# A change to a kernel

A Trainium2 kernel in raw Bass. Each change is traced through the code before it is run; then its result is given, and at the end why.

## The inputs

From the reference program:

~~~python
D_MODEL = 1024
BATCH = 1
SEQ = 256
DEPTH = 1
HEAD_DIM = 64
N_HEADS_MOBA = 8
N_HEADS_SB = 8
D_MOBA = N_HEADS_MOBA * HEAD_DIM
D_SB = N_HEADS_SB * HEAD_DIM
MOBA_BLOCK = 256
MOBA_TOP_K = 3
Q_CHUNK = 128
ROPE_THETA = 500000.0
ROPE_DIM = HEAD_DIM // 4
D_FF = 2816
FFN_RES = 0.5
EPS = 1e-6
D_IN = 3 * D_MOBA + 3 * D_SB + 2 * D_MODEL
NEG = -1e30
N_HEADS_FOX = 8
N_HEADS_DSA = 8
N_IDX_HEADS = 8
IDX_DIM = 64
TOPK_MAX = 256
Q_BLOCK = 128
N_BUCKETS = 32
MAX_DISTANCE = 128
NEG_INF = -1e30
FOX_W = N_HEADS_FOX * HEAD_DIM
DSA_W = N_HEADS_DSA * HEAD_DIM
IDX_Q_W = N_IDX_HEADS * IDX_DIM
IN_SPLITS = (FOX_W, FOX_W, FOX_W, N_HEADS_FOX,
             DSA_W, HEAD_DIM, HEAD_DIM,
             IDX_Q_W, IDX_DIM, N_IDX_HEADS,
             D_MODEL, D_MODEL)
IN_WIDTH = 3 * FOX_W + N_HEADS_FOX + DSA_W + 2 * HEAD_DIM + IDX_Q_W + IDX_DIM + N_IDX_HEADS + 2 * D_MODEL
_drawn_inputs = setup_inputs
def setup_inputs(seed=0):
    out = dict(first_inputs(seed))
    for name, value in second_inputs(seed + 1).items():
        if name != "x":
            out[name + "_2"] = value
    return out
def setup_inputs(seed=0):
    import zlib
    import numpy as np
    out = dict(_drawn_inputs(seed))
    spreads = {}
    factors = {'b_gate': 8.0,
     'ffn1_norm_2': 4.404,
     'mix_norm_2': 3.404,
     'b_forget_2': 41.151,
     'fox_q_norm_2': 8.0,
     'fox_k_norm_2': 8.0,
     'dsa_q_norm_2': 8.0,
     'dsa_k_norm_2': 8.0,
     'ffn2_norm_2': 7.235,
     'rel_bias_2': 3.108}
    for name, (base, spread) in spreads.items():
        noise = np.random.default_rng([zlib.crc32(name.encode()), seed]).standard_normal(out[name].shape)
        drawn = base * np.exp(spread * noise) if base else spread * noise
        out[name] = __import__('jax').numpy.asarray(drawn.astype(out[name].dtype))
    for name, factor in factors.items():
        out[name] = (out[name] * factor).astype(out[name].dtype)
    return out
~~~

## The kernel

This version passes the check below. Parts that the changes do not touch are left out, as marked.

~~~python
from contextlib import ExitStack
import concourse.bass as bass
from concourse import mybir
F32 = mybir.dt.float32
F32R = mybir.dt.float32r
I32 = mybir.dt.int32
ALU = mybir.AluOpType
ACT = mybir.ActivationFunctionType
AX_X = mybir.AxisListType.X
P = 128
SEQ = 256
DM = 1024
FF = 2816
HD = 64
NH = 8
HW = NH * HD
# ... lines 17 to 23 left out
TOPK = min(256, SEQ // 4)
# ... lines 25 to 64 left out
def items_of(b):
    if b == 0:
        out = [(10, "TR", ("qa", 0)), (11, "TR", ("ka", 0)), (12, "TR", ("qa", 1)), (14, "TR", ("ka", 1))]
        out += [(t, "SM", ("moba", h)) for h, t in enumerate((13, 15, 16, 17, 19, 20, 21, 22))]
        out += [(18, "TR", ("qb", 0)), (23, "TR", ("kb", 0)), (24, "TR", ("qb", 1)), (26, "TR", ("kb", 1))]
        out += [(t, "SB", ("sb", h)) for h, t in enumerate((25, 27, 28, 30, 31, 33, 34, 36))]
    else:
        out = [(6, "TR", ("iq", 0)), (7, "TR", ("iq", 1)), (9, "TR", ("ik", 0)), (12, "CU", ())]
        out += [(t, "IX", h) for h, t in enumerate((10, 10, 11, 11, 12, 13, 13, 14))]
        out += [(16, "TR", ("fq", 0)), (17, "TR", ("dk", 0)), (18, "TR", ("fq", 1))]
        out += [(19, "TR", ("fk", 0)), (20, "TR", ("fk", 1))]
        out += [(t, "SM", ("fox", h)) for h, t in enumerate((21, 22, 23, 24, 25, 26, 27, 28))]
        out += [(29, "TR", ("dq", 0)), (30, "TR", ("dq", 1))]
# ... lines 78 to 81 left out
STACKED = ("qa", "kb", "iq", "fq", "dq")
def halves_of(it):
    kind, h = it.what if it.kind != "IX" else ("idx", it.what)
    return {"moba": [("qa", h // 4), ("ka", h // 4)], "sb": [("qb", h // 4), ("kb", h // 4)],
            "fox": [("fq", h // 4), ("fk", h // 4)], "dsa": [("dq", h // 4), ("dk", 0)],
            "idx": [("iq", h // 4), ("ik", 0)]}[kind]
def plan():
    items, i, m, reads = {0: [], 1: []}, 0, 0, {"a": 0, "d": 0}
    ix = softs = sbs = trs = 0
    flat = []
    for b in (0, 1):
        for slot, kind, what in items_of(b):
            it = Item()
            it.b, it.slot, it.kind, it.what, it.i, it.m = b, slot, kind, what, i, m
# ... lines 96 to 98 left out
            it.read = reads[it.reader]
# ... lines 100 to 102 left out
            if kind == "TR":
                it.trs = trs
                trs += 1
# ... lines 106 to 117 left out
ITEMS, FLAT = plan()
HEADS = [it for it in FLAT if it.kind in ("SM", "SB")]
SM_AT = dict(soft=1, exp=2, inv=2, scale=3, turn=3, out=4, norm=5)
# ... lines 121 to 124 left out
def build(nc, a, out):
    ctx = ExitStack()
    with ctx:
# ... lines 128 to 131 left out
        banks = ctx.enter_context(nc.psum_tensor("banks", [P, 8, NB], F32))
        bank = [banks[:, i, :] for i in range(8)]
# ... lines 134 to 174 left out
        dk_twice = mb("dk_twice", [P, SEQ], F32R)
        dk_rest = mb("dk_rest", [P, 2, SEQ], F32R)
        dk_rows = mb("dk_rows", [P, TT, 2 * HD])
        ik_twice, ik_rest = twice[1][:, 0, :], rest[1][:, 0:2, :]
        dv = mb("dv", [P, TT, HD])
# ... lines 180 to 182 left out
        hg = mb("hg", [P, 4])
# ... lines 184 to 279 left out
        qk_hi = sem("qk_hi")
        zeroed = sem("zeroed")
# ... lines 282 to 286 left out
        read_d = sem("read_d")
# ... lines 288 to 380 left out
        def scale_of(name):
            return {"qa": HD ** -0.5, "qb": HD ** -0.5, "ka": 1.0, "kb": 1.0, "iq": 1.0,
                    "fq": hg[:, 0:1], "fk": hg[:, 1:2], "dq": hg[:, 2:3]}[name]
        def norm_part(k):
            return slice(0, 18) if k == 0 else slice(18, 34)
        def branch_of(it):
            return 0 if it.what[0] in ("moba", "fox") else 1
# ... lines 388 to 391 left out
        def rsqrt(eng, link, who, dst, src, n, mean):
            v, y, t = (z[:, 0:n] for z in newton[who])
            y0 = guess[who][:, 0:n]
            link(eng.tensor_scalar(v, src, mean, EPS, ALU.mult, ALU.add))
            link(eng.tensor_scalar(y0, v.bitcast(I32), -0.5, float(0x5F3759DF), ALU.mult, ALU.add))
            link(eng.tensor_scalar(v, v, -0.5, None, ALU.mult))
            y0 = y0.bitcast(F32)
            for k in range(3):
                y1 = dst if k == 2 else y
# ... lines 401 to 411 left out
        def head_norm(eng, link, src, n):
            tmp = gate[:, :, 3 * NB:3 * NB + n * HD]
            link(eng.tensor_tensor(tmp, src, src, ALU.mult))
            w, rows4 = HD, tmp.rearrange("p t (h d) -> p t h d", d=HD)
# ... lines 416 to 420 left out
            link(rsqrt(eng, link, 1, hss_p[:, 0:TT * n], hss_p[:, 0:TT * n], TT * n, 1.0 / HD))
            for tt in range(TT):
                ins = eng.tensor_tensor(src[:, tt, :].rearrange("p (h d) -> p h d", d=HD),
                                        src[:, tt, :].rearrange("p (h d) -> p h d", d=HD),
                                        hss_p[:, tt * n:(tt + 1) * n].rearrange("p (h o) -> p h o", o=1)
                                        .to_broadcast([P, n, HD]), ALU.mult)
# ... lines 427 to 430 left out
        def _(sp):
            def load_x(n):
                c = slice(n * NB, (n + 1) * NB)
# ... lines 434 to 437 left out
            def put(u, dst, src, signal=None):
                sp.dma_start(dst, src).then_inc(signal or raw_in[u % RAWS], 16)
# ... lines 440 to 497 left out
        def _(pool):
            def zero_rest():
                for odd, r in ((0, slice(HD, P)), (1, slice(0, HD))):
                    for half in range(2):
                        pool.memset(rest[half][r, odd:4:2, :].bitcast(F32), 0.0)
                    ins = pool.memset(dk_rest[r, odd, :].bitcast(F32), 0.0)
# ... lines 504 to 518 left out
            for m in range(1, 7):
# ... lines 520 to 537 left out
                if m == 5:
# ... lines 539 to 543 left out
                    for k, name in enumerate(("fox_q_norm_2", "fox_k_norm_2", "dsa_q_norm_2", "dsa_k_norm_2")):
                        for r in range(2):
                            pool.dma_start(hg[r * HD:(r + 1) * HD, k:k + 1],
                                           a[name].rearrange("(d o) -> d o", o=1)).then_inc(mix_in, 16)
                    pool.dma_start(bfor, a["b_forget_2"].partition_broadcast(P)).then_inc(mix_in, 16)
            cu = [it for it in ITEMS[1] if it.kind == "CU"][0]
            pool.wait_ge(read_a, cu.read)
# ... lines 551 to 574 left out
            dsa = [it for it in HEADS if it.b == 1 and it.what[0] == "dsa"]
            for h in range(NH):
                if h >= 2:
                    pool.wait_ge(read_d, dsa[h - 2].read)
# ... lines 579 to 581 left out
        def _(act):
# ... lines 583 to 587 left out
            def split_hi(u):
# ... lines 589 to 592 left out
                act.activation(w_hi[u % SLOTS][:, 0:n], raw[u % RAWS][:, 0:n], ACT.Copy).then_inc(hi_done, 1)
            def turned_hi(ph, qs):
                for q in qs:
                    tt, n = quarters(ph)[q]
                    act.wait_ge(x_turned, 4 * PREP_OF[ph] + q + 1)
                    act.activation(xT_hi[:, 4 * n:4 * n + 4, tt * P:(tt + 1) * P],
                                   bank[turn_banks(ph)[q]][:].rearrange("p (k t) -> p k t", k=4),
                                   ACT.Copy).then_inc(xT_hi_done, 1)
            def first_x_hi(j):
                act.wait_ge(x_turned, j + 1)
                for i in range(2):
                    k = 2 * j + i
                    ins = act.activation(xT_hi[:, k, :], bank[4 + j][:, i * SEQ:(i + 1) * SEQ], ACT.Copy,
                                         scale=gain_cols[:, k:k + 1])
# ... lines 607 to 624 left out
            def first_silu(ph):
                for tt in range(TT):
# ... lines 627 to 631 left out
                    act.activation(gsil[tt], bank[tt][:, 0:CH], ACT.Silu,
                                   scale=rstd[:, 2 * g + tt:2 * g + tt + 1]).then_inc(silu_done, 1)
            def first_hidden_hi(ph):
                act.wait_ge(h_turned, FIRST_OF[ph] + 1)
                act.activation(hT_hi[:, 0:2, :], bank[2].rearrange("p (k t) -> p k t", k=2), ACT.Copy).then_inc(hT_hi_done, 1)
            def rstd_rows_in(ph):
                act.wait_ge(rows_mm, FFN_OF[ph] + 1)
                act.activation(rstd_rows, bank[3][:, 0:SEQ], ACT.Copy).then_inc(rows_copied, 1)
            def low(ph, c, p):
# ... lines 641 to 650 left out
                act.activation(low_part, banks[:, b:b + 2, SEQ:NB], ACT.Copy).then_inc(low_copied, 1)
# ... lines 652 to 656 left out
            def pair_round(ph, c, p):
                n = pairs_before(ph, c) + p
                act.wait_ge(pair_h, n + 1)
                act.activation(hT_hi[:, 2 * c + p, :], pair_rows[p][:, 0, :], ACT.Copy).then_inc(pair_hi, 1)
            def ffn(ph):
                u0 = BASE[ph]
                if ph == "F0":
                    act.wait_ge(gain_copied, 1)
                    for u in range(2):
# ... lines 666 to 668 left out
                        else:
                            act.wait_ge(first_half[1], 16)
                            act.activation(gate_half(w_hi[1]), gate_half(raw[1]), ACT.Copy).then_inc(first_half_hi[1], 1)
# ... lines 672 to 674 left out
                        act.activation(up_half(w_hi[u]), up_half(raw[u]), ACT.Copy).then_inc(hi_done, 1)
# ... lines 676 to 705 left out
                for s in range(NCH + 1, NCH + 6):
                    for u in next_units(ph, s):
                        split_hi(u)
                    if ph == "F0" and s == NCH + 1:
                        act.wait_ge(vrow_mm, 1)
                        act.activation(lag_rows, bank[1][0:NH, 0:SC], ACT.Copy).then_inc(vrow_sb, 1)
# ... lines 712 to 715 left out
            def mixer(b):
# ... lines 717 to 722 left out
                def r(tt):
                    return rstd[:, 2 * g + tt:2 * g + tt + 1]
                def evac(j, tts=(0, 1)):
                    def mv(dst, src, last=False):
                        ins = act.activation(dst, src, ACT.Copy, scale=r(tt))
                        if last:
                            ins.then_inc(evac_act, 1)
                    if j == 0:
                        act.wait_ge(rstd_done, g + 1)
                    for tt in tts:
                        src = bank[2 * (j % 2) + tt]
                        wait_chunk(act, ph, j, tt)
                        if b == 0:
                            if j in (2, 5):
                                mv((v_a, v_b)[j // 3][:, tt, :], src[:], True)
                            else:
                                c0 = HW * (j % 3)
                                mv(xg[:, tt, c0:c0 + HW], src[:], True)
                        elif j == 1:
                            mv(lgf[:, 8 * tt:8 * tt + 8], src[:, 0:8])
                            mv(dk_rows[:, tt, 0:HD], src[:, 8:72])
                            mv(dv[:, tt, :], src[:, 72:136])
                            mv(xg[:, tt, 640:704], src[:, 136:200])
                            mv(xg[:, tt, 704:768], src[:, 136:200])
                            mv(ifw[:, 8 * tt:8 * tt + 8], src[:, 200:208], True)
                        elif j == 4:
                            mv(v_a[:, tt, :], src[:], True)
                        else:
                            c0 = {0: 0, 2: 0, 3: 512, 5: 0}[j]
                            mv(xg[:, tt, c0:c0 + HW], src[:], True)
                def gate_rows(j):
                    fox = [it for it in HEADS if it.what[0] == "fox"]
                    if j < 8:
                        act.wait_ge(read_d, fox[3].read)
                    for tt in range(TT):
                        wait_chunk(act, ph, j, tt)
                        act.activation(gate[:, tt, (j - 6) * NB:(j - 5) * NB], bank[2 * (j % 2) + tt][:], ACT.Copy,
                                       scale=r(tt)).then_inc(gated, 1)
                def sum_rows(it):
                    act.wait_ge(scored, it.i + 1)
                    act.activation(ncum[:, 0:P], bank[4 + it.i % 2][0:NH, 0:P], ACT.Copy, scale=-1.0)
                    act.activation(ncum[:, P:SC], bank[4 + it.i % 2][0:NH, 0:SEQ], ACT.Copy, scale=-1.0).then_inc(read_a, 1)
                def turn(it):
                    name, half = it.what
# ... lines 767 to 787 stand in the diff
                        act.wait_ge(head_out if HEADS[it.m - 2].kind == "SB" else turned, it.m - 1)
                    k = 2 * (it.m % 8)
                    s, e = score[it.m % 2], prob[it.m % 2]
                    act.activation(e[:, 0:P], s[:, 0:P], ACT.Exp, bias=rowmin[:, k:k + 1], scale=-1.0,
                                   accum_out=rowsum[:, k:k + 1])
                    act.activation(e[:, P:SC], s[:, P:SC], ACT.Exp, bias=rowmin[:, k + 1:k + 2], scale=-1.0,
                                   accum_out=rowsum[:, k + 1:k + 2]).then_inc(exped, 1)
                def scale_probs(it):
                    k, e = 2 * (it.m % 8), prob[it.m % 2]
                    act.wait_ge(inverted, it.softs + 1)
                    act.activation(e[:, 0:P], e[:, 0:P], ACT.Copy, scale=rowinv[:, k:k + 1])
                    act.activation(e[:, P:SC], e[:, P:SC], ACT.Copy, scale=rowinv[:, k + 1:k + 2]).then_inc(scaled_a, 1)
                def finish_pair(it):
                    act.wait_ge(head_out, it.m + 1)
                    act.activation(y_cols[branch_of(it)][:, it.what[1] // 2, :], head_bank(it)[:, 0:SEQ], ACT.Copy)\
                        .then_inc(head_read, 2)
                def square_heads(k):
                    act.wait_ge(evac_act, 18 + 2 * k)
                    if k:
                        act.wait_ge(heads_summed, 1)
                    act.activation(head_squares, xg[:, :, k * HW:(k + 1) * HW], ACT.Square).then_inc(heads_squared, 1)
                def guess_heads(k):
                    act.wait_ge(heads_meaned, k + 1)
                    c = norm_part(k)
                    link(act.activation(head_guess[:, c], head_means[:, c], ACT.Ln))
                    act.activation(head_guess[:, c], head_guess[:, c], ACT.Exp, scale=-0.5).then_inc(heads_guessed, 1)
                def copy_turned(it):
                    act.wait_ge(turned, it.m + 1)
                    if it.m >= 2:
                        act.wait_ge(head_out, it.m - 1)
                    act.activation(probT[it.m % 2][:], head_bank(it)[:, 0:SC], ACT.Copy).then_inc(copied, 1)
                def sb_softplus(it):
                    act.wait_ge(clamped, it.sbs + 1)
                    t = soft[it.m % 2]
                    link(act.activation(t[:], t[:], ACT.Exp))
                    act.activation(t[:], t[:], ACT.Ln, bias=1.0).then_inc(softplus, 1)
                def sb_weights(it):
                    act.wait_ge(weighed, it.sbs + 1)
                    e = weights_of(it)
                    act.activation(e[:], e[:], ACT.Exp).then_inc(w_done, 1)
                def relu(it):
                    act.wait_ge(scored, it.i + 1)
                    if it.ix >= 2:
                        act.wait_ge(indexed, it.ix - 1)
                    act.activation(soft[it.ix % 2][:], bank[4 + it.i % 2][:, 0:SC], ACT.Relu,
                                   scale=HD ** -0.5).then_inc(read_a, 1)
                def y_round(br, n):
# ... lines 835 to 840 left out
                    k = slice(2 * n, 2 * n + 2)
                    act.activation(yT_hi[br][:, k, :], y_cols[br][:, k, :], ACT.Copy).then_inc(y_hi, 1)
                for slot in range(LAST_SLOT):
                    j, q = divmod(slot, 4)
                    for it in ITEMS[b]:
                        if it.kind == "SM" and slot - it.slot == SM_AT["out"]:
                            copy_turned(it)
                    for it in ITEMS[b]:
# ... lines 849 to 855 left out
                    for it in ITEMS[b]:
                        if it.kind == "SM" and it.what[0] == "fox" and slot - it.slot == SM_AT["scale"]:
                            scale_probs(it)
                    for it in ITEMS[b]:
                        if it.kind == "SM" and slot - it.slot == SM_AT["exp"]:
                            exps(it)
                    if b == 1 and slot == 10:
                        act.wait_ge(logf, 1)
                        link(act.activation(lgt, lgt, ACT.Exp, scale=-1.0))
                        act.activation(lgt, lgt, ACT.Ln, bias=1.0).then_inc(lnf, 1)
                    for it in ITEMS[b]:
# ... lines 867 to 870 left out
                        if slot - it.slot == 1 and it.kind == "TR":
# ... lines 872 to 880 left out
                    for it in ITEMS[b]:
# ... lines 882 to 888 left out
                    if b == 0 and slot == 13:
                        act.wait_ge(tri_in, 16)
                        act.activation(tri_r[:, P:2 * P], ones, ACT.Copy)
                        act.activation(tri_r[:, 0:P], tri_ge, ACT.Copy).then_inc(tri_done, 1)
# ... lines 893 to 904 left out
                for q, (tt, n) in enumerate(Q_MIX):
                    act.wait_ge(m_turned, 4 * b + q + 1)
                    act.activation(xT_hi[:, 4 * n:4 * n + 4, tt * P:(tt + 1) * P],
                                   bank[4 + q][:].rearrange("p (k t) -> p k t", k=4), ACT.Copy).then_inc(mT_hi, 1)
# ... lines 909 to 921 left out
        def _(dve):
# ... lines 923 to 932 left out
            def residual(ph, q):
# ... lines 934 to 936 left out
                c = slice(n * NB, (n + 1) * NB)
# ... lines 938 to 944 left out
            def turned_lo(ph, q):
                tt, n = quarters(ph)[q]
                dve.wait_ge(xT_hi_done, 4 * PREP_OF[ph] + q + 1)
                t = slice(tt * P, (tt + 1) * P)
# ... lines 949 to 958 left out
            def seam(ph):
# ... lines 960 to 985 left out
                for what in order:
                    (residual if what[0] == "r" else turned_lo)(ph, int(what[1]))
# ... lines 988 to 1102 left out
            def mixer(b):
# ... lines 1104 to 1110 left out
                def rotate():
                    dve.wait_ge(evac_act, 4)
                    dve.wait_ge(sin_done, 2)
                    v = xg[:].rearrange("p t (h d) -> p t h d", d=HD)
# ... lines 1115 to 1126 left out
                def mean_heads(k):
                    c = norm_part(k)
                    rows = head_sums[:, c][:, 0:16].rearrange("p (t h) -> p t h", t=TT)
                    if k == 0:
                        tmp = y[0][:, :, 0:HD]
                        link(dve.tensor_tensor(tmp, dk_rows[:, :, 0:HD], dk_rows[:, :, 0:HD], ALU.mult))
                        dve.tensor_reduce(head_sums[:, 16:18].rearrange("p (t h) -> p t h", t=TT),
                                          tmp.rearrange("p t (h d) -> p t h d", d=HD), AX_X, ALU.add)
                    dve.wait_ge(heads_squared, k + 1)
                    dve.tensor_reduce(rows, head_squares.rearrange("p t (h d) -> p t h d", d=HD), AX_X, ALU.add)\
                        .then_inc(heads_summed, 1)
                    dve.wait_ge(heads_summed, k + 1)
                    dve.tensor_scalar(head_means[:, c], head_sums[:, c], 1.0 / HD, EPS, ALU.mult, ALU.add)\
                        .then_inc(heads_meaned, 1)
                def norm_heads(k):
# ... lines 1142 to 1147 left out
                    for tt in range(TT):
                        v = xg[:, tt, k * HW:(k + 1) * HW].rearrange("p (h d) -> p h d", d=HD)
                        f = g0[:, 8 * tt:8 * tt + 8].rearrange("p (h o) -> p h o", o=1)
                        ins = dve.tensor_tensor(v, v, f.to_broadcast([P, NH, HD]), ALU.mult)
                    ins.then_inc(rows_ready, 1)
                def norm_dk():
                    for tt in range(TT):
                        ins = dve.tensor_scalar(dk_rows[:, tt, 0:HD], dk_rows[:, tt, 0:HD],
                                                head_guess[:, 16 + tt:17 + tt], None, ALU.mult)
                    link(ins)
                    dve.tensor_copy(dk_rows[:, :, HD:2 * HD], dk_rows[:, :, 0:HD]).then_inc(rows_ready, 1)
                def narrow():
# ... lines 1160 to 1166 left out
                    dve.tensor_scalar(hg[:, 0:1], hg[:, 0:1], HD ** -0.5, None, ALU.mult)
                    link(dve.tensor_scalar(hg[:, 2:3], hg[:, 2:3], HD ** -0.5, None, ALU.mult))
# ... lines 1169 to 1179 left out
                def soften(it):
# ... lines 1181 to 1183 left out
                    S, s = bank[4 + it.i % 2], score[it.m % 2]
                    kind, h = it.what
                    k = 2 * (it.m % 8)
                    def masked(c, bias, first, to):
                        return dve.tensor_tensor_reduce(s[:, c], S[:, c], bias, -1.0, first, ALU.add, ALU.min,
# ... lines 1189 to 1194 left out
                    masked(slice(0, P), bias[:, 0:P], 3e38, k)
                    ins = masked(slice(P, SC), bias[:, P:SC], 3e38, k + 1)
                    ins.then_inc(read_d, 1)
                def invert(it):
# ... lines 1199 to 1201 left out
                    if it.what[0] != "fox":
# ... lines 1203 to 1207 left out
                def sb_clamp(it):
# ... lines 1209 to 1214 left out
                    dve.tensor_tensor(s[:], bank[4 + it.i % 2][:, 0:SC], past, ALU.add).then_inc(read_d, 1)
                    dve.wait_ge(read_d, it.read)
# ... lines 1217 to 1220 left out
                    t, hi, lo = soft[k], soft_hi[k], soft_lo[k]
                    link(dve.tensor_tensor(t[:], score[k][:], t[:], ALU.max))
                    dve.wait_ge(head_out if HEADS[it.m - 2].kind == "SM" else turned, it.m - 1)
                    link(dve.tensor_copy(hi[:], t[:]))
                    dve.tensor_tensor(lo[:], t[:], hi[:], ALU.subtract).then_inc(kept, 1)
                def sb_weigh(it):
                    dve.wait_ge(turned, it.m + 1)
                    if it.sbs >= 4:
                        dve.wait_ge(head_out, it.m - 3)
                    dve.tensor_tensor(weights_of(it)[:], score[it.m % 2][:], head_bank(it)[:, 0:SC], ALU.subtract)\
                        .then_inc(weighed, 1)
                def accumulate(it):
                    h = it.what
                    dve.wait_ge(read_a, it.read)
                    for tt, c in ((0, slice(0, P)), (1, slice(P, SC))):
                        wt = ifw[:, 8 * tt + h:8 * tt + h + 1]
                        src = soft[it.ix % 2][:, c]
                        if h == 0:
                            ins = dve.scalar_tensor_tensor(index[:, c], src, wt, causal[:, c], ALU.mult, ALU.add)
                        else:
                            ins = dve.scalar_tensor_tensor(index[:, c], src, wt, index[:, c], ALU.mult, ALU.add)
                    ins.then_inc(indexed, 1)
                    dve.wait_ge(indexed, it.ix + 1)
                def top_round(k):
                    for tt, c in ((0, slice(0, P)), (1, slice(P, SC))):
                        src = index if k == 0 else work
                        ins = dve.max(m8[:, 8 * tt:8 * tt + 8], src[:, c])
                    link(ins)
                    if k < TOPK // 8 - 1:
                        for tt, c in ((0, slice(0, P)), (1, slice(P, SC))):
                            ins = dve.match_replace(work[:, c], m8[:, 8 * tt:8 * tt + 8], src[:, c], -3e38)
                        link(ins)
                def select(tt):
                    c = (slice(0, P), slice(P, SC))[tt]
                    thr = m8[:, 8 * tt + 7:8 * tt + 8]
                    n = ngt[:, tt:tt + 1]
                    link(dve.tensor_scalar(sel[:, c], index[:, c], thr, None, ALU.is_gt, ALU.add, accum_out=n))
                    dve.tensor_scalar(n, n, -1.0, float(TOPK), ALU.mult, ALU.add)
                    eq, cs = soft[0][:, c], soft[1][:, c]
                    link(dve.tensor_scalar(eq, index[:, c], thr, None, ALU.is_equal))
                    link(dve.tensor_tensor_scan(cs, eq, eq, 0.0, ALU.add, ALU.max))
                    link(dve.scalar_tensor_tensor(cs, cs, n, eq, ALU.is_le, ALU.mult))
                    link(dve.tensor_tensor(sel[:, c], sel[:, c], cs, ALU.add))
                    link(dve.tensor_scalar(sel[:, c], sel[:, c], -1.0, -NEG, ALU.add, ALU.mult))
# ... lines 1265 to 1271 stand in the diff
                    if name in ("dk", "ik"):
                        for odd in range(2):
                            r = slice(HD * odd, HD * odd + HD)
                            if name == "dk":
                                ins = dve.scalar_tensor_tensor(dk_rest[r, odd, :], S[r, 0:SEQ], hg[r, 3:4],
                                                               dk_twice[r, :], ALU.mult, ALU.subtract)
                            else:
                                ins = dve.tensor_tensor(ik_rest[r, odd, :], S[r, 0:SEQ], ik_twice[r, :], ALU.subtract)
                        ins.then_inc(read_d, 1)
                        return
                    scale = scale_of(name)
                    for odd in range(2):
# ... lines 1284 to 1289 stand in the diff
                    ins.then_inc(read_d, 1)
                def y_rest(br, n):
                    dve.wait_ge(y_hi, 4 * b + 2 * br + n + 1)
                    k = slice(2 * n, 2 * n + 2)
                    dve.tensor_tensor(yT_lo[br][:, k, :], y_cols[br][:, k, :], yT_hi[br][:, k, :],
                                      ALU.subtract).then_inc(y_lo, 1)
                def merge(br, qs=range(4)):
                    for q in qs:
                        tt, n = Q_MIX[q]
                        if tt == 0:
                            dve.wait_ge(tile_done, TILES[ph] + PROJ + 2 * br + n + 1)
                        else:
                            dve.wait_ge(unit_used, BASE[ph] + 20 + 2 * br + n + 1)
                        dve.wait_ge(sigmoid, 4 * b + 2 * br + tt + 1)
                        c = slice(n * NB, (n + 1) * NB)
                        gt = gate[:, tt, br * DM + n * NB:br * DM + (n + 1) * NB]
                        dst = xg[:, tt, c] if br == 0 else gt
                        ins = dve.tensor_tensor(dst, gt, bank[2 * n + tt][:], ALU.mult)
                        if br == 1:
                            link(ins)
                            ins = dve.tensor_tensor(xg[:, tt, c], xg[:, tt, c], gt, ALU.add)
                        ins.then_inc(merged, 1)
                rounds = {t: k for k, t in enumerate((20, 22, 23, 24, 25, 26, 27, 28)[:TOPK // 8])}
                for slot in range(LAST_SLOT):
                    j, q = divmod(slot, 4)
                    if b == 0 and slot == 9:
                        rotate()
                    for it in ITEMS[b]:
                        d = slot - it.slot
                        if it.kind == "SB" and d == SB_AT["weigh"]:
                            sb_weigh(it)
                        if it.kind == "SM" and d == SM_AT["soft"]:
                            soften(it)
                        if it.kind == "SB" and d == SB_AT["clamp"]:
                            sb_clamp(it)
                        if it.kind == "SB" and d == SB_AT["keep"]:
# ... lines 1326 to 1331 stand in the diff
                    if b == 0 and q == 0 and 7 <= j <= 10:
                        dve.wait_ge(tri_done, 1)
                        gate_rows(j - 1)
                    if b == 1:
                        if slot == 9:
                            narrow()
                        if slot == 11:
                            log_f()
                        if slot == 16:
                            norm_heads(0)
                            norm_dk()
                        if slot == 18:
                            norm_heads(1)
                    rests = [it for it in ITEMS[b] if it.kind == "TR" and slot - it.slot == 1]
                    ahead = slot != 17 if b == 1 else slot in (13, 15)
                    for it in rests if ahead else ():
                        turn_rest(it)
                    t = slot - 1 if b == 1 and slot in (9, 10) else slot
                    if t % 4 in (1, 3) and 1 < t < 42:
                        for u in next_units(ph, t // 4)[t % 4 // 2:t % 4 // 2 + 1]:
                            split_lo(u)
                    for it in rests if not ahead else ():
                        turn_rest(it)
                    if b == 1 and slot == 17:
                        mean_heads(1)
                    if b == 1 and slot == 14:
                        mean_heads(0)
                    for it in ITEMS[b]:
                        d = slot - it.slot
                        if it.kind == "IX" and d == 1:
# ... lines 1362 to 1368 stand in the diff
                        split_lo(next_units(ph, 10)[1])
                    if slot == 45:
                        merge(1, (0, 1))
                    if b == 1 and slot in (29, 30):
                        select(slot - 29)
                    if slot == 43:
                        merge(0, (0, 1))
                        y_rest(1, 1)
                def merged_lo(q):
                    tt, n = Q_MIX[q]
                    dve.wait_ge(mT_hi, 4 * b + q + 1)
                    t = slice(tt * P, (tt + 1) * P)
                    dve.tensor_tensor(xT_lo[:, 4 * n:4 * n + 4, t],
                                      bank[4 + q][:].rearrange("p (k t) -> p k t", k=4),
                                      xT_hi[:, 4 * n:4 * n + 4, t], ALU.subtract).then_inc(mT_lo, 1)
                split_lo(u0 + 24)
                merged_lo(0)
                merged_lo(1)
                merge(1, (2, 3))
                split_lo(u0 + 25)
                merged_lo(2)
                merged_lo(3)
                split_lo(u0 + 26)
                split_lo(u0 + 27)
                for u in next_units(ph, 13):
                    split_lo(u)
            ffn("F0")
            mixer(0)
            ffn("F1")
            ffn("F2")
            mixer(1)
            ffn("F3")
            for q, (tt, n) in enumerate(Q_FFN):
                c = slice(n * NB, (n + 1) * NB)
                wait_quarter(dve, "F3", q)
                dve.scalar_tensor_tensor(x[:, tt, c], acc_bank("F3", tt, n)[:], half_rstd[:, tt:tt + 1], x[:, tt, c],
                                         ALU.mult, ALU.add).then_inc(gained, 1)
        @block.tensor
        def _(pe):
            def three(dst, st, hi, lo, mhi, mlo, start, stop):
                pe.matmul(dst, st(hi), mhi, start=start, stop=False)
                pe.matmul(dst, st(hi), mlo, start=False, stop=False)
                return pe.matmul(dst, st(lo), mhi, start=False, stop=stop)
            def rows(u, width, k4, col=0, n=NB):
                o = k4 * width + col
                return w_hi[u % SLOTS][:, o:o + n], w_lo[u % RAWS][:, o:o + n]
            def four(u, tt, dst, k0, first, last, n=NB, hi=xT_hi, lo=xT_lo):
                for k4 in range(4):
                    mh, ml = rows(u, n, k4, 0, n)
                    m = three(dst, lambda z, k=k0 + k4: z[:, k, tt * P:(tt + 1) * P], hi, lo, mh, ml,
# ... lines 1419 to 1449 left out
            def first_columns(hf, s):
                c = slice(s * CH, (s + 1) * CH)
# ... lines 1452 to 1572 left out
            def spread_rows(ph):
                if ph in FIRST_OF:
                    turn_hidden(ph)
                else:
                    pe.wait_ge(pair_summed, PAIRS[ph] + 2)
                pe.wait_ge(diag_done, 2 * FFN_OF[ph] + 2)
                pe.matmul(bank[3][:, 0:SEQ], ones, rstd_diag, start=True, stop=True).then_inc(rows_mm, 1)
            def ffn(ph):
                if ph in FIRST_OF:
                    begin(ph, lambda tt, hf: first_chunk(ph, tt, hf))
                else:
                    first_pairs(ph)
                for c in range(1, NCH):
                    pair_chunk(ph, c)
                for d in range(NCH):
                    u = BASE[ph] + 2 * NCH + d
                    pe.wait_ge(lo_done, u + 1)
                    if d < FIRST[ph]:
                        pe.wait_ge(hT_lo_done, FIRST_OF[ph] + 1)
                    else:
                        pe.wait_ge(pair_lo, pairs_before(ph, d) + 2)
                    if d == 0:
                        pe.wait_ge(pair_summed, pairs_before(ph, NCH - 1))
                    for q, (tt, n) in enumerate(Q_FFN):
                        if d == NCH - 1 and q == 3 and ph in NEXT:
                            turn_x(NEXT[ph], 0)
                        for k in range(2):
                            mh, ml = rows(u, DM, k, n * NB)
                            m = three(acc_bank(ph, tt, n)[:], lambda z: z[:, 2 * d + k, tt * P:(tt + 1) * P],
                                      hT_hi, hT_lo, mh, ml, d == 0 and k == 0, d == NCH - 1 and k == 1)
                        if d == NCH - 1 and q < 3:
                            m.then_inc(tile_done, 1)
                    m.then_inc(unit_used, 1)
                    if ph == "F0" and d == 1:
                        pe.wait_ge(table_in, 32)
                        pe.wait_ge(pair_summed, pairs_before(ph, NCH - 1) + 1)
                        pe.matmul(bank[1][0:NH, 0:SC], lgt[0:32, 0:NH], onehot, start=True, stop=True)\
                            .then_inc(vrow_mm, 1)
            def mixer(b):
                ph = ("M0", "M1")[b]
                u0 = BASE[ph]
                if b == 0:
                    pe.wait_ge(const_in, 32)
                    pe.wait_ge(vrow_sb, 1)
                def score_bank(it):
                    if it.i >= 2:
                        was = FLAT[it.i - 2]
                        pe.wait_ge(read_sem(was), was.read)
                    return bank[4 + it.i % 2]
                def read_sem(was):
                    return read_d if was.reader == "d" else read_a
                def sum_rows(it):
                    pe.wait_ge(rows_ready, 3)
                    S = score_bank(it)
                    pe.matmul(S[0:NH, 0:P], lgf[:, 0:8], tri_le, start=True, stop=True)
                    pe.matmul(S[0:NH, P:SEQ], lgf[:, 0:8], ones, start=True, stop=False)
                    pe.matmul(S[0:NH, P:SEQ], lgf[:, 8:16], tri_le, start=False, stop=True).then_inc(scored, 1)
                def turn(it):
                    name, half = it.what
                    if b == 0:
                        if name in ("qa", "ka"):
                            pe.wait_ge(rows_ready, 2)
                        else:
                            pe.wait_ge(evac_act, {"qb": 8, "kb": 10}[name])
                    elif name == "iq":
                        pe.wait_ge(evac_act, 14)
                    elif name == "ik":
                        pe.wait_ge(evac_act, 16)
                    elif name == "dq":
                        pe.wait_ge(dq_ready, 1)
                    else:
                        pe.wait_ge(rows_ready, {"fq": 4, "dk": 5, "fk": 6}[name])
                    S = score_bank(it)
                    if name in ("dk", "ik"):
                        rows = dk_rows[:] if name == "dk" else xg[:, :, 640:768]
                        for tt in range(TT):
                            ins = pe.transpose(S[:, tt * P:(tt + 1) * P], rows[:, tt, :], ident)
                        ins.then_inc(scored, 1)
                        return
                    c0 = {"qa": 0, "ka": 512, "qb": 0, "kb": 512, "iq": 0, "fq": 0, "fk": 512, "dq": 0}[name]
                    c0 += 2 * P * half
                    for k in range(2):
                        for tt in range(TT):
                            ins = pe.transpose(S[:, k * SEQ + tt * P:k * SEQ + (tt + 1) * P],
                                               xg[:, tt, c0 + k * P:c0 + (k + 1) * P], ident)
                    ins.then_inc(scored, 1)
                def operands(it):
                    kind, h = it.what if it.kind != "IX" else ("idx", it.what)
                    k, j = divmod(h, 4)
                    st = stat[k][:, j, :]
                    if kind == "idx":
                        return st, ik_twice, ik_rest[:, h % 2, :]
                    if kind == "dsa":
                        return st, dk_twice[:], dk_rest[:, h % 2, :]
                    return st, twice[k][:, j, :], rest[k][:, j, :]
                def values(it, tt):
                    kind, h = it.what
                    if kind == "dsa":
# ... lines 1671 to 1677 stand in the diff
                        pe.matmul(S[:, 0:SEQ], st[:, 0:P], m1, start=True, stop=False)
                        pe.matmul(S[:, 0:SEQ], st[:, 0:P], m2, start=False, stop=True)
                        pe.matmul(S[:, SEQ:SC], st[:, P:SEQ], m1[:, P:SEQ], start=True, stop=False)
                        pe.matmul(S[:, SEQ:SC], st[:, P:SEQ], m2[:, P:SEQ], start=False, stop=True).then_inc(scored, 1)
                    else:
                        pe.matmul(S[:, 0:P], st[:, 0:P], m1[:, 0:P], start=True, stop=False)
                        pe.matmul(S[:, 0:P], st[:, 0:P], m2[:, 0:P], start=False, stop=True)
                        pe.matmul(S[:, P:SC], st[:, P:SEQ], m1, start=True, stop=False)
                        pe.matmul(S[:, P:SC], st[:, P:SEQ], m2, start=False, stop=True).then_inc(scored, 1)
                def turn_free(it):
                    if it.m >= 2 and it.m_odd:
                        pe.wait_ge(head_read, it.m - 1)
                    elif it.m >= 2:
                        was = HEADS[it.m - 2]
                        if was.kind == "SM":
                            pe.wait_ge(copied, was.softs + 1)
                        else:
                            pe.wait_ge(weighed, was.sbs + 1)
                    return head_bank(it)
                def turn_probs(it):
                    if it.what[0] == "fox":
                        pe.wait_ge(scaled_a, it.what[1] + 1)
                    else:
                        pe.wait_ge(scaled_d, 8 * b + it.what[1] + 1)
                    B = turn_free(it)
                    for k in range(3):
                        ins = pe.transpose(B[:, k * P:(k + 1) * P], prob[it.m % 2][:, k * P:(k + 1) * P], ident)
                    ins.then_inc(turned, 1)
                def sb_sum(it):
                    pe.wait_ge(tri_done, 1)
                    pe.wait_ge(kept, it.sbs + 1)
                    B = turn_free(it)
                    tri, one = tri_r[:, 0:P], tri_r[:, P:2 * P]
                    hi, lo = soft_hi[it.m % 2], soft_lo[it.m % 2]
                    pe.matmul(B[:, 0:SC], tri, hi[:], start=True, stop=False)
                    pe.matmul(B[:, 0:SC], tri, lo[:], start=False, stop=False)
                    pe.matmul(B[:, P:SEQ], one, hi[:, SEQ:SC], start=False, stop=False)
                    pe.matmul(B[:, P:SEQ], one, lo[:, SEQ:SC], start=False, stop=True).then_inc(turned, 1)
                def head_pair(it):
                    was = HEADS[it.m - 1]
                    if it.kind == "SM":
                        pe.wait_ge(copied, it.softs + 1)
                        w0, w1 = probT
                    else:
                        pe.wait_ge(w_done, it.sbs + 1)
                        w0, w1 = weights_of(was), weights_of(it)
                    O = head_bank(it)
                    O0, O1 = O[0:HD, 0:SEQ], O[HD:P, 0:SEQ]
                    pe.matmul(O0[:, P:SEQ], values(was, 1), w0[:, SEQ:SC], start=True, stop=False,
                              skip_group_check=True)
                    pe.matmul(O1, values(it, 0), w1[:, 0:SEQ], start=True, stop=False, skip_group_check=True)
                    pe.matmul(O0, values(was, 0), w0[:, 0:SEQ], start=False, stop=True, skip_group_check=True)
# ... lines 1730 to 1765 left out
                for slot in range(4, LAST_SLOT):
# ... lines 1767 to 1771 left out
                    for it in ITEMS[b]:
# ... lines 1773 to 1779 left out
                        if it.kind == "TR" and d == 0:
# ... lines 1781 to 1859 left out
~~~

## The check

Each version is built for the chip and then run in the instruction-level simulator with its race detector on. The run must end, and the outputs must be finite and agree with the reference within bounds. A version can fail by a data race, a semaphore race, a deadlock, NaN or inf, wrong values, a read of memory that it has not written, or a refusal by the build. The simulator fills memory that was never written with NaN and refuses most reads of bytes that still belong to an earlier tile. The race detector takes semaphore waits and drains, with what follows from them, as order. Queue order serves between TensorE's matmuls and transposes, except in the row-tile case below; on another engine it does not order a compute instruction's write after an earlier compute instruction's read, whatever the distance. It also counts as data races, when nothing orders them, two engines on one PSUM bank and 32-partition quadrant, reads included; two matmuls from different row tiles of one tiling mode into one bank and quadrant; and two Pool instructions in which different Q7 cores both read or both write the same 16 partitions, the cores being counted from each operand's start partition. A wait on an engine's compute instruction covers its earlier compute instructions. Most reads of SBUF or PSUM bytes last written under another tensor's name are refused, padding included.

## Change 1, to the kernel above

~~~diff
--- before.py
+++ after.py
@@ -767,21 +767,25 @@
                     act.wait_ge(scored, it.i + 1)
                     S = bank[4 + it.i % 2]
                     if name == "dk":
-                        act.activation(dk_twice[:], S[:, 0:SEQ], ACT.Copy, scale=hg[:, 3:4]).then_inc(qk_hi, 1)
+                        act.activation(dk_twice[:], S[:, 0:SEQ], ACT.Copy, scale=hg[:, 3:4]).then_inc(qk_hi, 3)
                         return
                     if name == "ik":
-                        act.activation(ik_twice, S[:, 0:SEQ], ACT.Copy).then_inc(qk_hi, 1)
+                        act.activation(ik_twice, S[:, 0:SEQ], ACT.Copy).then_inc(qk_hi, 3)
                         return
                     scale = scale_of(name)
                     dst = stat[half] if name in STACKED else twice[half]
                     for odd in range(2):
-                        r, o = slice(HD * odd, HD * odd + HD), slice(HD * (1 - odd), HD * (1 - odd) + HD)
+                        r = slice(HD * odd, HD * odd + HD)
                         src = S[r, :].rearrange("p (k t) -> p k t", k=2)
                         f = scale if isinstance(scale, float) else scale[r]
-                        if name not in STACKED:
-                            act.activation(dst[o, odd:4:2, :], src, ACT.Copy, scale=f)
-                        ins = act.activation(dst[r, odd:4:2, :], src, ACT.Copy, scale=f)
-                    ins.then_inc(qk_hi, 1)
+                        act.activation(dst[r, odd:4:2, :], src, ACT.Copy, scale=f)\
+                            .then_inc(qk_hi, 2 if odd and name in STACKED else 1)
+                    if name not in STACKED:
+                        act.wait_ge(qk_hi, 3 * it.trs + 2)
+                        for odd in range(2):
+                            r, o = slice(HD * odd, HD * odd + HD), slice(HD * (1 - odd), HD * (1 - odd) + HD)
+                            ins = act.activation(dst[o, odd:4:2, :], dst[r, odd:4:2, :], ACT.Copy)
+                        ins.then_inc(qk_hi, 1)
                 def exps(it):
                     act.wait_ge(read_d, it.read)
                     if it.m >= 2:
@@ -1265,7 +1269,7 @@
                     dve.tensor_tensor(sel[:, c], sel[:, c], causal[:, c], ALU.add).then_inc(selected, 1)
                 def turn_rest(it):
                     name, half = it.what
-                    dve.wait_ge(qk_hi, it.trs + 1)
+                    dve.wait_ge(qk_hi, 3 * it.trs + 1)
                     if name not in STACKED:
                         dve.wait_ge(zeroed, b + 1)
                     S = bank[4 + it.i % 2]
@@ -1284,6 +1288,8 @@
                         r, o = slice(HD * odd, HD * odd + HD), slice(HD * (1 - odd), HD * (1 - odd) + HD)
                         src = S[r, :].rearrange("p (k t) -> p k t", k=2)
                         f = scale if isinstance(scale, float) else scale[r]
+                        if odd:
+                            dve.wait_ge(qk_hi, 3 * it.trs + 2)
                         hi = (stat if name in STACKED else twice)[half][r, odd:4:2, :]
                         lo = stat[half][o, odd:4:2, :] if name in STACKED else rest[half][r, odd:4:2, :]
                         ins = dve.scalar_tensor_tensor(lo, src, f, hi, ALU.mult, ALU.subtract)
@@ -1326,6 +1332,8 @@
                             sb_keep(it)
                         if it.kind == "SM" and it.what[0] == "fox" and d == SM_AT["inv"]:
                             invert(it)
+                    if b == 1 and slot - 1 in rounds and slot % 2 == 0:
+                        top_round(rounds[slot - 1])
                     for it in ITEMS[b]:
                         if it.kind == "SM" and it.what[0] != "fox" and slot - it.slot == SM_AT["inv"]:
                             invert(it)
@@ -1362,7 +1370,7 @@
                             accumulate(it)
                     if slot in Y_AT[b][0:3]:
                         y_rest(*divmod(Y_AT[b].index(slot), 2))
-                    if b == 1 and slot in rounds:
+                    if b == 1 and slot in rounds and slot % 2 == 0:
                         top_round(rounds[slot])
                     if slot == 44:
                         merge(0, (2, 3))
@@ -1671,7 +1679,9 @@
                         return dv[:, tt, :]
                     return (v_b if kind == "sb" else v_a)[:, tt, h * HD:(h + 1) * HD]
                 def scores(it):
-                    pe.wait_ge(read_d, max(t.read for t in ITEMS[b] if t.kind == "TR" and t.what in halves_of(it)))
+                    halves = [t for t in ITEMS[b] if t.kind == "TR" and t.what in halves_of(it)]
+                    pe.wait_ge(read_d, max(t.read for t in halves))
+                    pe.wait_ge(qk_hi, 3 * max(t.trs for t in halves) + 3)
                     S = score_bank(it)
                     st, m1, m2 = operands(it)
                     if it.kind == "SB":
~~~

### Trace

1. The hunks in order.
 - ACT `turn`: `qk_hi` rises by 3 per TR item instead of 1. The second half of `twice` (the `o` rows) is copied from SBUF `dst[r]` instead of from PSUM `S`.
 - DVE `turn_rest`: the first wait becomes `3 * it.trs + 1`, and `odd` 1 gets a wait for `3 * it.trs + 2`.
 - DVE slot loop, two hunks: the top-k rounds at odd slots move to the start of the next even slot. They touch `m8` and `work`.
 - PE `scores`: one more wait, `qk_hi` at `3 * trs + 3`.

2. Count of `qk_hi` per item.
 - "dk" and "ik" add 3 in one instruction.
 - A STACKED name adds 1 for `odd` 0 and 2 for `odd` 1, which makes 3.
 - "ka", "qb" and "fk" add 1, 1, and 1 on the last copy, which makes 3.
 - With `trs` 0 (qa0) the values are 1, 3. With `trs` 1 (ka0) they are 4, 5, 6.
 - Block 0 has 8 TR items and block 1 has 10 (iq0, iq1, ik, fq0, dk, fq1, fk0, fk1, dq0, dq1), so the last value is 54.
 - `trs` comes from the `plan` order and is global over both blocks, so block 1 starts at 24.
 - All printed increments come from ACT in queue order, so no wait can be met by a rival increment. An increment above 1 on a compute instruction already occurs in `.then_inc(head_read, 2)`, and 3 is the same form.

3. Can ACT wait for itself for ever? `act.wait_ge(qk_hi, 3 * it.trs + 2)` follows the two activations that bring the value from 3·trs to 3·trs+2. For ka0 it waits for 5, reached by those two. It ends.

4. Is the read-after-write on ACT ordered? The copies read `dst[r, odd:4:2, :]` for both `odd`. The wait for 3·trs+2 is met only when the `odd` 1 activation completes, and a wait on an instruction covers the earlier `odd` 0. Closed.

5. Are the right cells filled? For `odd` 0 the source is rows 0:64 of j 0 and 2, and the target rows 64:128 of j 0 and 2. For `odd` 1 the source is rows 64:128 of j 1 and 3, and the target rows 0:64 of j 1 and 3. The targets are disjoint from both sources, and all eight (half, j) cells are filled as before.
 The values match too: the earlier line wrote the scaled `src` rounded to the tile's type, and now that rounded value is copied with no second scale. The declaration of `twice` is left out; copying a value into the type it already has changes nothing. An activation from SBUF to SBUF is legal, and the row shift of 64 is the one that the old line made.

6. Do ACT and DVE now meet in one PSUM bank? With `qk_hi` at 3·trs+1, DVE reads `S[0:64]` while ACT may still read `S[64:128]` of the same bank. The Trainium skill's PSUM page says that collisions go by bank and 32-partition quadrant, reads included, and that different quadrants of one bank may be used at once. Rows 0:64 are quadrants 0 and 1, and rows 64:128 are 2 and 3. DVE reaches rows 64:128 only after `dve.wait_ge(qk_hi, 3 * it.trs + 2)`, when ACT's last read of `S` is complete, because the later copies read SBUF. For "dk" and "ik" the single increment comes after the whole read. Closed.

7. SBUF in that overlap, STACKED case: DVE `odd` 0 reads `stat` rows 0:64 j 0, 2 and writes rows 64:128 j 0, 2, while ACT `odd` 1 writes rows 64:128 j 1, 3. Disjoint. In the other case DVE reads `twice[r]` and writes `rest[r]`, while ACT's copies only read those `r` cells or write `o` cells, which are of the other row half at the same j. For j 0 DVE reads rows 0:64 and ACT writes 64:128. No overlap.

8. When is the score bank given back? `score_bank` waits for `read_d` at `was.read`, raised by the last DVE instruction of `turn_rest`. That instruction comes after the 3·trs+2 wait, so ACT's reads precede it. The copies that may still run do not use the bank.

9. `read_d` no longer implies that the `o` rows of `twice` are written. The only printed reader is `operands`, called from `scores`, which now waits for `3 * max(t.trs for t in halves) + 3`. For moba head 0 the halves are qa0 (trs 0) and ka0 (trs 1), so the wait is for 6, after the copies. For head 4, qa1 and ka1 (trs 2, 3) give 12. For fox head 0, fq0 and fk0: fk0 is later and all its three increments are covered. For idx heads, ik's 3 cover it.
 DVE's own wait was on the same ACT item, and the extra copies wait only for ACT itself, so no new cycle appears.

10. Reuse of `twice` and `stat`. qb0 (slot 18) overwrites `twice[0]`, which ka0's copies read. Heads 0 to 3 ran `scores` at slots 13 to 17 with the wait for 6 or more. The qb0 transposes come later on PE, and ACT waits for `scored` of them, so the old copies, matmul reads and DVE reads are all before. qb1 at 24 follows heads 4 to 7 (19 to 22) likewise. fk1 at 20 follows the IX scores on `ik_twice`. DVE's early `odd` 0 write into `stat` still follows an ACT instruction that waited for `scored`. Closed.

11. Top-k rounds. `TOPK` is min(256, 64) = 64, so there are 8 rounds at 20, 22, 23, 24, 25, 26, 27, 28 numbered 0 to 7.
 - Even slots 20 and 22 run rounds 0 and 1.
 - At 24, `slot - 1 in rounds` gives round 2 early, and later `rounds[24]` gives 3.
 - At 26: 4, then 5. At 28: 6, then 7.
 - Slots 21 and 23 fail the parity test; slot 22 has `slot - 1` = 21, not in rounds; slot 30 has 29, not in rounds.
 Each round runs once, in order.

12. Is anything after the rounds moved past? `select(0)` runs at slot 29, after round 7 at 28. The lives of `work` and `m8` keep their first and last uses (20 and 28), so an alias in left-out lines meets the same span. Inside a round each write and read pair is parted by `link(ins)`; neighbours are `invert`, `soften` and `sb_keep`, which name other tiles. `top_round` waits on no other engine, so its move adds no cross-engine cycle.

13. Left-out lines: whether any other line waits on `qk_hi` is not printed, nor are the waits of the second zeroing of `rest`. The copies touch `twice` only, so the zeroing is not affected by them.

14. Weighing: no fault was found. The riskiest new access is DVE's read of `S` beside ACT's, closed by the quadrant split and `dve.wait_ge(qk_hi, 3 * it.trs + 2)`. Next is PE's read of the copied rows, closed by `pe.wait_ge(qk_hi, 3 * max(t.trs for t in halves) + 3)`. The forecast is that the version passes; the remaining doubt lies in unseen users of `qk_hi`.

Verdict before the run: it passes the check (chance of passing: 90 in 100).

### Result

The version passed the check. It also gave the right result on a Trainium2 chip.

## Why change 1 passed

A near version failed with a data race:

~~~text
PsumBankConflict: PSUM bank conflict (core 0): DVE READ(banks) and the earlier Activation READ(banks) both use PSUM bank 5, partitions 0-31, and nothing orders them: the earlier instruction is Activation instruction #135 and engine DVE is only synchronized with Activation instructions through #133.
Prior Instruction I-1110 : ACT Activation out=[dt.float32r@twice0_set+65536:[[1024, 64], [512, 2], [1, 256]]] in=[dt.float32@banks_set+2560:[[4096, 64], [1, 512]], 0, 1, 0] func=ActivationFunctionType.Copy 
[cut]
~~~

From that version to this one:

~~~diff
--- before.py
+++ after.py
@@ -782,9 +782,8 @@
                             .then_inc(qk_hi, 2 if odd and name in STACKED else 1)
                     if name not in STACKED:
+                        act.wait_ge(qk_hi, 3 * it.trs + 2)
                         for odd in range(2):
                             r, o = slice(HD * odd, HD * odd + HD), slice(HD * (1 - odd), HD * (1 - odd) + HD)
-                            src = S[r, :].rearrange("p (k t) -> p k t", k=2)
-                            f = scale if isinstance(scale, float) else scale[r]
-                            ins = act.activation(dst[o, odd:4:2, :], src, ACT.Copy, scale=f)
+                            ins = act.activation(dst[o, odd:4:2, :], dst[r, odd:4:2, :], ACT.Copy)
                         ins.then_inc(qk_hi, 1)
                 def exps(it):
@@ -1628,6 +1627,4 @@
                         was = FLAT[it.i - 2]
                         pe.wait_ge(read_sem(was), was.read)
-                        if was.kind == "TR":
-                            pe.wait_ge(qk_hi, 3 * was.trs + 3)
                     return bank[4 + it.i % 2]
                 def read_sem(was):
~~~

The easiest place to break is the bank that ACT and DVE now read in overlap. `turn_rest` starts on `S[0:64]` as soon as `qk_hi` reaches `3 * it.trs + 1`, while ACT still has work for that item.

It holds because ACT's remaining PSUM read, for `odd` 1, covers rows 64:128. That is other quadrants, and DVE goes there only after `3 * it.trs + 2`. The mirrored copies, `act.activation(dst[o, odd:4:2, :], dst[r, odd:4:2, :], ACT.Copy)`, read SBUF. The new `act.wait_ge(qk_hi, 3 * it.trs + 2)` makes the `dst[r]` they read complete.

In the near version those copies read `src` from `S[r]`. The message shows one: its input starts at element 2560, bank 5, over 64 partitions from 0, and its output starts at partition 64 of `twice0_set`. That is the `odd` 0 mirror, likely of item ("ka", 0). It is ACT #135. DVE was synchronized through #133, which fits the `odd` 0 activation and the `+ 1` wait. Both read partitions 0-31 with no order between them.

The rule is the check's and the message's: two engines on one bank and quadrant conflict, reads included. The PSUM page of the Trainium skill agrees and calls it a hardware error.

The trace in hindsight. The forecast was right. Step 6 decided it: the quadrant split, and "the later copies read SBUF", which is exactly what the near version lacked. At least two details are false, without effect on the verdict. Step 12 puts the last use of `m8` at slot 28, but `select` still reads it as `thr` at slots 29 and 30; those calls did not move, so the span is unchanged all the same. Step 1 puts the moved rounds at the start of the even slot, but they stand after its first loop over `ITEMS[b]`.

Recounted: 8 plus 10 TR items times 3 gives 54; ka0 gives 4, 5, 6; heads 0 and 4 wait for 6 and 12; the rounds run as 0, 1, then 2 and 3, 4 and 5, 6 and 7 at slots 20, 22, 24, 26, 28.

Step 8 also explains why `score_bank` needs no `qk_hi` wait.

Step 12 rested partly on left-out lines: where `work` and `m8` lie, and parts of `soften` and `invert`. Step 13 left open other waits on `qk_hi`. The pass settles both for the simulator, and the correct result on the chip agrees.

To carry over. When a consumer's wait is lowered to an earlier increment of the same producer, list every producer instruction after that increment that still reads the PSUM bank, and check its quadrants against the consumer's, reads included.
